# A change to a kernel

A Trainium2 kernel in raw Bass. Each change is traced through the code before it is run; then its result is given, and at the end why.

## The inputs

From the reference program:

~~~python
D_MODEL = 1024
BATCH = 1
SEQ = 256
DEPTH = 1
MLA_HEADS = 8
QK_NOPE_DIM = 64
QK_ROPE_DIM = 32
QK_HEAD_DIM = QK_NOPE_DIM + QK_ROPE_DIM
V_HEAD_DIM = 64
Q_LORA_RANK = 256
KV_LORA_RANK = 128
ROPE_THETA = 10000.0
Q_BLOCK = 128
MLA_OUT = MLA_HEADS * V_HEAD_DIM
MLA_IN = Q_LORA_RANK + KV_LORA_RANK + QK_ROPE_DIM
RWKV_HEADS = 8
RWKV_HEAD_DIM = 64
RWKV_DIM = RWKV_HEADS * RWKV_HEAD_DIM
DECAY_LORA = 64
ICLR_LORA = 64
VRES_LORA = 32
GATE_LORA = 128
RWKV_GN_EPS = 64e-5
RWKV_IN = 3 * RWKV_DIM + DECAY_LORA + ICLR_LORA + GATE_LORA
N_IN = MLA_IN + RWKV_IN
MIX_DIM = MLA_OUT + RWKV_DIM
N_EXPERTS = 32
TOP_K = 4
D_FF_EXPERT = D_MODEL
SWIGLU_LIMIT = 7.0
SWIGLU_ALPHA = 1.702
EXPERT_BLOCK = 128
DEEPNORM_ALPHA = (2 * DEPTH) ** 0.25
DEEPNORM_BETA = (8 * DEPTH) ** -0.25
LN_EPS = 1e-5
RMS_EPS = 1e-6
DEPTH_2 = 2
D_MIX = D_MODEL
HEAD_DIM = 64
FOX_WIDTH = D_MIX // 4
DIL_WIDTH = D_MIX // 4
HGRN_WIDTH = D_MIX // 2
FOX_HEADS = FOX_WIDTH // HEAD_DIM
HGRN_EXPAND = 128
def setup_inputs(seed=0):
    out = dict(first_inputs(seed))
    for name, value in second_inputs(seed + 1).items():
        if name != "x":
            out[name + "_2"] = value
    return out
def setup_inputs(seed=0):
    import zlib
    import numpy as np
    out = dict(_drawn_inputs(seed))
    spreads = {}
    factors = {'q_norm_g': 3.226,
     'kv_norm_g': 3.079,
     'mla_out_g': 2.913,
     'rwkv_w2': 4.918,
     'rwkv_a2': 3.145,
     'rwkv_k_k': 5.948,
     'rwkv_k_a': 5.257,
     'rwkv_gn_g': 4.098,
     'rwkv_gn_b': 4.517,
     'router_b': 3.451,
     'exp_b1': 7.83,
     'exp_b2': 5.177,
     'ffn1_norm_2': 4.718,
     'mix_norm_2': 4.033,
     'hgrn_lower_bounds_2': 32.443,
     'hgrn_out_norm_2': 24.764,
     'ffn2_norm_2': 5.658,
     'final_norm_2': 8.212}
    for name, (base, spread) in spreads.items():
        noise = np.random.default_rng([zlib.crc32(name.encode()), seed]).standard_normal(out[name].shape)
        drawn = base * np.exp(spread * noise) if base else spread * noise
        out[name] = jnp.asarray(drawn.astype(out[name].dtype))
    for name, factor in factors.items():
        out[name] = (out[name] * factor).astype(out[name].dtype)
    return out
~~~

## The kernel

This version passes the check below. Parts that the changes do not touch are left out, as marked.

~~~python
from contextlib import ExitStack
import numpy as np
import concourse.bass as bass
from concourse import mybir
ALU = mybir.AluOpType
ACT = mybir.ActivationFunctionType
F32 = mybir.dt.float32
F32R = mybir.dt.float32r
I32 = mybir.dt.int32
U8 = mybir.dt.uint8
AX_X = mybir.AxisListType.X
P = 128
T = 256
# ... lines 14 to 17 left out
HEADS = 8
# ... lines 19 to 21 left out
RW = 512
HP = RW // P
RWT = 14
CH = 64
NCH = T // CH
EXP_M05 = float(np.exp(-0.5))
# ... lines 28 to 36 left out
RING = 12
RING2 = 4
SLOT = 2048
ADA_UNITS, IN_UNITS = 24, 8
WO_SLOTS = (11, 8, 9)
EXPERT_UNITS = 12
FFN_UNITS, MIX_UNITS, WOUT_UNITS = 33, 14, 4
LAYER_UNITS = 2 * FFN_UNITS + MIX_UNITS + WOUT_UNITS
ADA_THIRD = ADA_UNITS // 3
ORDER = ([("ada0", n, n) for n in range(ADA_THIRD)] + [("in", n, (8 + n) % RING) for n in range(IN_UNITS)]
         + [("ada1", n, (n + 4) % 8) for n in range(ADA_THIRD)] + [("ada2", n, (n + 4) % 8) for n in range(ADA_THIRD)]
         + [("wo", n, slot) for n, slot in enumerate(WO_SLOTS)])
UNIT = {(kind, n): u for u, (kind, n, _) in enumerate(ORDER)}
SLOT_OF = [slot for _, _, slot in ORDER]
U_EXP = len(ORDER)
SCRATCH = 8
# ... lines 53 to 66 left out
def shape_constants():
    i = np.arange(P)
    f = np.float32
    base, rwkv = {}, {}
# ... lines 71 to 108 left out
    row, col = i[:, None] % CH, np.arange(CH)[None]
# ... lines 110 to 115 left out
    rwkv["no_start"] = np.tile((np.arange(HP * T) % CH != 0), (P, 1))
# ... lines 117 to 121 left out
    at, where = 0, {}
    for name, a in parts.items():
        where[name] = (at, a.shape[1])
# ... lines 125 to 136 left out
    at, out = base, {}
# ... lines 138 to 147 left out
        self.engine, self.sem, self.own, self.count = engine, sem, own, {}
    def tell(self, ins, name):
        self.count[name] = self.count.get(name, 0) + 1
        ins.then_inc(self.sem(name), 1)
    def step(self, ins, name=None):
        name = name or self.own
        self.tell(ins, name)
        self.engine.wait_ge(self.sem(name), self.count[name])
# ... lines 156 to 164 left out
    def sem(self, name):
        return self.pool[self.names.setdefault(name, len(self.names))]
# ... lines 167 to 173 left out
def build(nc, A, out, stop=None):
    with ExitStack() as ctx:
        names = {}
        def sb(name, shape, dt=F32, where=ctx, align=32):
            names[name] = names.get(name, 0) + 1
            if names[name] > 1:
                name = f"{name}_{names[name]}"
            return where.enter_context(nc.sbuf_tensor(name, shape, dt, align_bytes=align))
        xT = sb("xT", [P, DC, T])
        hT = sb("hT", [P, DC, T])
# ... lines 184 to 187 left out
        ring = sb("ring", [P, RING, SLOT], where=to_experts, align=1024)
        bank = [ctx.enter_context(nc.psum_tensor(f"bank{i}", [P, 512], F32)) for i in range(8)]
        loaded = [ctx.enter_context(nc.semaphore(f"slot_loaded{i}")) for i in range(RING)]
# ... lines 191 to 195 left out
        used = ctx.enter_context(nc.semaphore("ring_units_used"))
        used_down = ctx.enter_context(nc.semaphore("down_units_used"))
        loaded_odd = [ctx.enter_context(nc.semaphore(f"odd_slot_loaded{i}")) for i in range(8)]
# ... lines 199 to 201 left out
        ident, ones, heads64 = const("ident"), const("ones"), const("heads64")
        def par(name, c=0, n=1):
            return params[:, AT[name] + c:AT[name] + c + n]
        def slot3(k, c):
            return ring[:, k, :].rearrange("p (c n) -> p c n", c=c)
        def load_unit(sp, kind, n, src, c=None):
# ... lines 208 to 219 left out
        def sum_ada(pe, third, b, units=range(ADA_THIRD)):
            for n in units:
                unit_ready(pe, f"ada{third}", n)
                for j in range(4):
                    ins = nc.tensor.matmul(b[32 * j:32 * j + 32, :], c_wide[:, n, :], ring[:, unit_slot(f"ada{third}", n), 512 * j:512 * j + 512],
                                           start=(n == 0), stop=(n == ADA_THIRD - 1), skip_group_check=True)
                ins.then_inc(used, 1)
            return ins
        def turned_columns(tiles):
            return tiles.rearrange("p (k j x) -> p j k x", k=4, j=4)[:, :, :, 0]
# ... lines 230 to 238 left out
        ps = sb("ps", [P, RWT, T], where=block1)
        c_wide = sb("c_wide", [P, DC, 32], where=block1)
        mod_rows = sb("mod_rows", [P, 512], where=block1)
# ... lines 242 to 271 left out
        with ExitStack() as c1, Stage(nc, pool) as S:
            x_in = ps[:, 0:2 * D // T, :].rearrange("p (a c) t -> p a (c t)", a=TT)
            rows = sb("param_rows", [P, 2, P], where=c1)
# ... lines 275 to 290 left out
            roots = sb("latent_roots", [P, 2, T], where=c1)
# ... lines 292 to 306 left out
            def tile_low(dve, n):
                dve.wait_ge(sem("high_ready"), n + 1)
                nc.vector.tensor_tensor(w_parts[1][:, n % 3, :, :], tile_weights(n), w_parts[0][:, n % 3, :, :].bitcast(F32),
                                        ALU.subtract).then_inc(sem("low_ready"), 1)
            @S.block.sync
            def _(sp):
                sp.dma_start(rows[:, :, :], A["param_rows"].rearrange("(a p) d -> p a d", p=P)).then_inc(sem("rows_loaded"), 16)
# ... lines 314 to 318 left out
                for n in range(IN_UNITS):
                    at = 0 if n == 0 else 416 + 256 * (n - 1)
                    load_unit(sp, "in", n, cols8(A["w_in"][0], at), DC)
                    if n == 0:
                        sp.dma_start(base[:, FIRST:BASE_N], A["const_base"][:, FIRST:BASE_N]).then_inc(sem("tables_loaded"), 16)
                        sp.dma_start(posi[turn_rows, :], A["positions"].to_broadcast([P - NOPE, T])).then_inc(sem("tables_loaded"), 16)
# ... lines 325 to 332 left out
            def _(act):
# ... lines 334 to 341 left out
                act.wait_ge(used, UNIT[("ada0", ADA_THIRD - 1)] + 1)
# ... lines 343 to 349 left out
                for n in range(N_TILES):
# ... lines 351 to 353 left out
                    if n < N_MLA:
                        dst = (kv_lat[:, :], k_rot[turn_rows, :], q_lat[:, 0, :], q_lat[:, 1, :])[n]
                        src = bank[n][turn_rows, 0:T] if n == 1 else bank[n][:, 0:T]
# ... lines 357 to 380 left out
            def _(dve):
# ... lines 382 to 408 left out
                dve.wait_ge(sem("mod_turned"), 1)
                dst, bias = mod_third(0)
# ... lines 411 to 454 left out
            def _(pe):
                pe.wait_ge(sem("base_loaded"), 16)
                pe.wait_ge(sem("rows_loaded"), 16)
                nc.tensor.transpose(bank[1][:, 0:N_B], rows[0:N_B, 1, :], ident[0:N_B, 0:N_B]).then_inc(sem("params_turned"), 1)
                nc.tensor.transpose(bank[0][:, 0:N_A], rows[0:N_A, 0, :], ident[0:N_A, 0:N_A]).then_inc(sem("params_turned"), 1)
# ... lines 460 to 468 left out
                pe.wait_ge(sem("mod_rows_ready"), 1)
                for k in range(4):
                    ins = nc.tensor.transpose(bank[3][:, P * k:P * k + P], mod_rows[:, P * k:P * k + P], ident)
                ins.then_inc(sem("mod_turned"), 1)
                for n in range(N_TILES):
# ... lines 474 to 476 left out
                    if n == 6:
# ... lines 478 to 480 left out
                        nc.tensor.matmul(bank[6][:, T:2 * T], ones, squares[:, 2, :], start=True, stop=True).then_inc(sem("latent_sums"), 1)
                    for k, (w, h) in enumerate(parts_of([part[:, n % 3, :, :] for part in w_parts], h_parts)):
                        for c in range(DC):
# ... lines 484 to 486 left out
                            if k == 0 and c == 0 and n >= 4 and n % 2 == 0:
                                ins.then_inc(used, 1)
                    ins.then_inc(sem("tile_ready"), 1)
                pe.wait_ge(sem("tile_ready"), N_TILES)
                pe.sem_inc(used, 1)
        if stop == "inproj":
            return
# ... lines 494 to 500 stand in the diff
                    if h >= 2:
                        pe.wait_ge(sem("masked"), h - 1)
                    for a in range(TT):
                        ins = nc.tensor.matmul(bank[h % 2][:, AT_KEYS[a]:AT_KEYS[a] + KEYS[a]], lhs(h, a), rhs(h, KEYS[a]), start=True, stop=True)
                    ins.then_inc(sem("scores_ready"), 1)
                def turn(h):
                    pe.wait_ge(sem("probs_scaled"), h + 1)
                    if h >= 2:
                        pe.wait_ge(sem("turned_taken"), h - 1)
                    for j in range(3):
                        ins = nc.tensor.transpose(bank[2 + h % 2][:, P * j:P * j + P], S.probs[:, h % 2, P * j:P * j + P], ident)
                    ins.then_inc(sem("probs_turned"), 1)
                def values(h):
                    pe.wait_ge(sem("turned_taken"), h + 1)
                    if h >= 4 and h % 2 == 0:
                        pe.wait_ge(sem("out_taken"), h // 2 - 1)
                    o = bank[4 + h // 2 % 2][64 * (h % 2):64 * (h % 2) + 64, :]
                    nc.tensor.matmul(o[:, 0:T], v(h, 0), S.turned[:, h % 2, 0:T], start=True, stop=False, skip_group_check=True)
                    nc.tensor.matmul(o[:, P:T], v(h, 1), S.turned[:, h % 2, T:T + P], start=False, stop=True,
                                     skip_group_check=True).then_inc(sem("out_ready"), 1)
                scores(0)
                scores(1)
                before_turns()
                for h in range(n):
                    if h + 2 < n:
                        scores(h + 2)
# ... lines 527 to 532 stand in the diff
                def soften(h):
                    b = h % 2
# ... lines 535 to 552 left out
                    st.tell(nc.vector.tensor_copy(dst(pair), bank[4 + pair % 2][:, 0:T]), "out_taken")
# ... lines 554 to 564 left out
            def scalar(act, st, S, after_two):
                sem = S.sem
                def exps(h):
# ... lines 568 to 571 left out
                    for a in range(TT):
                        at = slice(AT_KEYS[a], AT_KEYS[a] + KEYS[a])
                        st.tell(nc.scalar.activation(S.probs[:, b, at], S.masked[:, b, at], ACT.Exp, bias=S.shift[:, b, a:a + 1],
                                                     scale=scale, accum_out=S.den[:, b, a:a + 1]), "probs_ready")
# ... lines 576 to 586 left out
        def attention_buffers(S, where):
# ... lines 588 to 590 left out
            S.peak = sb("peak", [P, 2, TT], where=where)
            S.shift = sb("shift", [P, 2, TT], where=where)
# ... lines 593 to 601 stand in the diff
            PAIRS = HEADS // 2
            def heads_of(i):
                return slice(2 * i, 2 * i + 2)
# ... lines 605 to 612 left out
            def _(pe):
                def pair(i):
                    if i >= 2:
                        pe.wait_ge(sem("q_taken"), i - 1)
# ... lines 617 to 631 left out
                def before_turns():
                    other_pairs()
                    pe.wait_ge(sem("v_taken"), TT)
                    pe.wait_ge(sem("k_taken"), PAIRS)
# ... lines 636 to 657 stand in the diff
                def take(i):
                    act.wait_ge(sem("q_ready"), i + 1)
                    st.tell(nc.scalar.activation(q_all[:, heads_of(i), :], pairs_of(bank[6 + i % 2][:, :]), ACT.Copy), "q_taken")
                    act.wait_ge(sem("k_ready"), i + 1)
                    st.tell(nc.scalar.activation(k_all[0:NOPE, heads_of(i), :], pairs_of(bank[4 + i % 2][0:NOPE, :]), ACT.Copy), "k_taken")
# ... lines 663 to 682 stand in the diff
                def rotate(i):
                    dve.wait_ge(sem("q_taken"), i + 1)
                    own, partner, turned = (b[r, heads_of(i), :] for b, r in ((q_all, own_rows), (q_all, partner_rows), (tmp, own_rows)))
                    nc.vector.tensor_tensor(turned, partner, tab[partner_rows, 3:4, :].to_broadcast([ROPE, 2, T]), ALU.mult)
                    st.step(nc.vector.tensor_tensor(own, own, tab[own_rows, 2:3, :].to_broadcast([ROPE, 2, T]), ALU.mult))
                    st.tell(nc.vector.tensor_tensor(own, own, turned, ALU.add), "rotated")
                def after_softening(h):
                    if h < PAIRS:
                        rotate(h)
                    if h == 1:
# ... lines 693 to 707 stand in the diff
        rwkv = block1.enter_context(ExitStack())
        rc = sb("rwkv_const", [P, RWKV_N], where=rwkv)
        alpha_rho = sb("alpha_rho", [P, HP, 2, T], where=rwkv)
        beta = sb("beta", [P, HP, T], where=rwkv)
        gate = sb("gate", [P, HP, T], where=rwkv)
# ... lines 713 to 718 stand in the diff
        kappa = ps[:, 4:8, :]
        ring_scratch = [ring[:, SCRATCH + j // 2, 1024 * (j % 2):1024 * (j % 2) + 1024] for j in range(8)]
        def rconst(name):
            at, n = RWKV_AT[name]
            return rc[:, at:at + n]
        def flat(ap):
# ... lines 725 to 733 stand in the diff
                sp.dma_start(wo_first[:, :, :], wo_rows(0)).then_inc(wo_first_loaded, 16)
                for n in range(ADA_THIRD):
                    load_ada(sp, 2, n)
            @S.block.tensor
            def _(pe):
                pe.wait_ge(recurrence_in, 48)
                for m in range(HP):
                    nc.tensor.matmul(bank[m // 2][:, T * (m % 2):T * (m % 2) + T], lora[0:64, P * m:P * m + P], ps[0:64, 12, :],
                                     start=True, stop=True).then_inc(sem("decay_ready"), 1)
# ... lines 743 to 778 stand in the diff
                for m in range(HP):
                    act.wait_ge(sem("decay_ready"), m // 2 * 2 + 2)
                    ins = nc.scalar.activation(sig[:, T * m:T * m + T], bank[m // 2][:, T * (m % 2):T * (m % 2) + T], ACT.Sigmoid,
                                               bias=par("rwkv_w0", m))
                st.tell(ins, "acts_done")
                for m in range(HP):
                    act.wait_ge(sem("iclr_ready"), m // 2 * 2 + 2)
# ... lines 786 to 801 stand in the diff
                    st.tell(nc.scalar.activation(nat[:, which, n % 2, :], bank[n % 4][:, :], ACT.Copy), "nat_taken")
# ... lines 803 to 836 stand in the diff
        NS = HP * 2 * TT
        with ExitStack() as c5, Stage(nc, pool) as S:
            sem = S.sem
            lt_a3, a2_a4 = (ring[:, SCRATCH + j, :].rearrange("p (s x t) -> p s x t", s=NS, x=2) for j in range(2))
# ... lines 841 to 845 left out
            us = w_kv_flat[:, 0:2 * RW].rearrange("p (a x y i) -> p a x y i", a=TT, x=HP, y=2)
            ta_t = sb("ta_t", [P, HP, T], where=c5)
            step_m = sb("step_m", [P, NCH, HP, P], where=c5)
            state = sb("state", [P, 2, HP, 64], where=c5)
# ... lines 850 to 855 stand in the diff
                return slice(P * hp + 64 * h2, P * hp + 64 * h2 + 64)
            def tokens(a, ph):
                return slice(P * a + CH * ph, P * a + CH * ph + CH)
# ... lines 859 to 864 left out
            def _(sp):
                sp.wait_ge(sem("ta_ready"), 1)
                load_unit(sp, "wo", 0, wo_rows(1), 2)
                for n in range(0, 8, 2):
                    k = (n + 4) % 8
                    sp.wait_ge(used, UNIT[("ada2", n + 1)] + 1)
                    sp.dma_start(ring[:, k:k + 2, :], up_rows(0, k)).then_inc(loaded[k], 16)
# ... lines 872 to 882 left out
            def _(pe):
# ... lines 884 to 981 left out
                for hp in range(HP):
                    for a in range(TT):
# ... lines 984 to 989 left out
                        for h2 in range(2):
                            for ph in range(2):
                                r = half_rows(ph)
# ... lines 993 to 998 stand in the diff
                    pe.wait_ge(sem("state_ready"), c)
                    for hp in range(HP):
# ... lines 1001 to 1005 left out
                pe.wait_ge(sem("states_ready"), 2 * (NCH - 1))
# ... lines 1007 to 1014 left out
                for ph in range(2):
                    for hp in range(HP):
                        for a in range(TT):
                            c = 2 * a + ph
                            at = CH * (2 * hp + a)
# ... lines 1020 to 1025 stand in the diff
                pe.wait_ge(sem("u_taken"), 2)
                for hp in range(HP):
                    for a in range(TT):
                        at = CH * (2 * hp + a)
# ... lines 1030 to 1041 left out
            def _(act):
                st = Steps(act, sem, "act_step")
                for h2 in range(2):
                    rows, other = half_rows(h2), half_rows(1 - h2)
# ... lines 1046 to 1048 left out
                nc.scalar.activation(states[:, 0, :, :], ident[:, None, :].to_broadcast([P, HP, P]), ACT.Copy, scale=0.0).then_inc(sem("cleared"), 1)
                for n in range(len(LEVELS)):
                    for q in range(2):
# ... lines 1052 to 1055 left out
                            act.wait_ge(sem("inv_ready"), q + 1)
                        st.tell(nc.scalar.activation(xs[:, 8 * q:8 * q + 8, :], bank[q][:, :].rearrange("p (s t) -> p s t", t=CH), ACT.Copy), "x_taken")
# ... lines 1058 to 1063 stand in the diff
                act.wait_ge(sem("cleared"), 1)
                act.wait_ge(sem("m_ready"), 1)
                for ph in range(2):
                    for h2 in range(2):
                        rows = half_rows(h2)
                        for a in range(TT):
# ... lines 1070 to 1075 stand in the diff
                        rows = half_rows(h2)
                        st.tell(nc.scalar.activation(states[rows, c, :, rows], state[rows, c % 2, :, :], ACT.Copy), "states_ready")
                act.wait_ge(used, UNIT[("ada2", ADA_THIRD - 1)] + 1)
# ... lines 1079 to 1082 left out
            def _(dve):
# ... lines 1084 to 1101 left out
                    st.step(nc.vector.tensor_tensor(inv_t[:, part, :], inv_t[:, part, :], eight("same"), ALU.add), "inv_ready")
# ... lines 1103 to 1105 left out
                    st.step(nc.vector.tensor_tensor(inv[:, part, :], inv[:, part, :], eight("same"), ALU.add), "inv_grown")
                mask(a2_a4, 3, 0, 6)
                for n, b in enumerate(LEVELS):
# ... lines 1109 to 1121 left out
                    if n == KAPPA_LEVEL + 2:
                        for m in range(HP):
                            nc.vector.tensor_scalar(gate[:, m, :], gate[:, m, :], par("rwkv_gn_g", m), None, ALU.mult)
# ... lines 1125 to 1130 stand in the diff
                        dve.wait_ge(sem("m_state"), c)
# ... lines 1132 to 1137 stand in the diff
                        ins = nc.vector.tensor_tensor(us[:, a, :, h2, :], bank[4 + a][:, :].rearrange("p (h x i) -> p h x i", h=HP, x=2)[:, :, h2, :],
                                                      za[:, 8 * h2 + a:8 * h2 + a + 7:2, 64:P], ALU.add)
                    st.tell(ins, "u_taken")
                dve.wait_ge(sem("mod_turned"), 1)
                dst, bias = mod_third(2)
# ... lines 1143 to 1148 left out
        with ExitStack() as c6, Stage(nc, pool) as S:
            sem = S.sem
            o = hT[:, 4:8, :]
            sq = sb("sq", [P, HP, T], where=c6)
# ... lines 1153 to 1159 left out
            def _(pe):
# ... lines 1161 to 1166 left out
                for j in range(2):
                    nc.tensor.matmul(bank[4 + j][:, :], heads64, pairs[j], start=True, stop=True).then_inc(sem("means"), 1)
# ... lines 1169 to 1172 left out
                for j in range(2):
                    pe.wait_ge(sem("squares"), j + 1)
                    nc.tensor.matmul(bank[6 + j][:, :], heads64, square_pairs[j], start=True, stop=True).then_inc(sem("vars"), 1)
# ... lines 1176 to 1179 left out
                for j in range(2):
                    pe.wait_ge(sem("roots"), j + 1)
                    ins = mix(6 + j)
                ins.then_inc(used, 1)
            @S.block.scalar
            def _(act):
                for j in range(2):
                    act.wait_ge(sem("centered"), j + 1)
                    nc.scalar.activation(square_pairs[j], pairs[j], ACT.Square).then_inc(sem("squares"), 1)
                for j in range(2):
                    act.wait_ge(sem("vars"), j + 1)
                    nc.scalar.activation(square_pairs[j], bank[6 + j][:, :], ACT.Sqrt, bias=64e-5, scale=1.0 / 64).then_inc(sem("roots"), 1)
            @S.block.vector
            def _(dve):
# ... lines 1194 to 1200 left out
                for j in range(2):
                    dve.wait_ge(sem("roots"), j + 1)
# ... lines 1203 to 1209 left out
        def layer_norm(S, x, root, sq, banks, total=None):
            sem = S.sem
            mean, var = bank[banks[0]][:, 0:T], bank[banks[1]][:, 0:T]
            def tensor(pe):
                if total is not None:
                    pe.wait_ge(sem("x_added"), 1)
                    nc.tensor.matmul(mean, ones, total, start=True, stop=True).then_inc(sem("mean_ready"), 1)
                else:
                    for c in range(DC):
                        pe.wait_ge(sem("x_ready"), c + 1)
                        ins = nc.tensor.matmul(mean, ones, x[:, c, :], start=(c == 0), stop=(c == DC - 1))
                    ins.then_inc(sem("mean_ready"), 1)
                for c in range(DC):
                    if c % 2 == 0:
                        pe.wait_ge(sem("squares"), c // 2 + 1)
                    ins = nc.tensor.matmul(var, ones, sq[:, c, :], start=(c == 0), stop=(c == DC - 1))
                ins.then_inc(sem("var_ready"), 1)
            def scalar(act):
                for j in range(4):
                    act.wait_ge(sem("centered"), j + 1)
                    nc.scalar.activation(sq[:, 2 * j:2 * j + 2, :], x[:, 2 * j:2 * j + 2, :], ACT.Square).then_inc(sem("squares"), 1)
                act.wait_ge(sem("var_ready"), 1)
                nc.scalar.activation(root, var, ACT.Sqrt, bias=1e-5, scale=1.0 / D).then_inc(sem("root_ready"), 1)
# ... lines 1233 to 1250 left out
        with ExitStack() as c7, Stage(nc, pool) as S:
            sem = S.sem
            sq = h_nat[:, :, :].rearrange("p a (c t) -> p (a c) t", t=T)
            root = sb("root", [P, T], where=c7)
# ... lines 1255 to 1274 left out
            def _(sp):
# ... lines 1276 to 1278 left out
                for n in (2, 3, 0, 1):
                    if 8 + n in WO_SLOTS:
                        sp.wait_ge(used, UNIT[("wo", WO_SLOTS.index(8 + n))] + 1)
# ... lines 1282 to 1284 left out
            def _(pe):
# ... lines 1286 to 1294 left out
                pe.sem_inc(used, 2)
# ... lines 1296 to 1419 left out
        PAIRS = E // 2
        LAST = PAIRS - 1
        with ExitStack() as c8:
# ... lines 1423 to 1432 left out
            with nc.Fori(0, n_passes) as p, Stage(nc, pool) as S:
                sem = S.sem
                @S.block.sync
                def _(sp):
                    def load_up(e, side):
                        for k in range(0, 8, 2):
                            sp.wait_ge(used, p * (8 * E) + (e * 8 + (U_EXP - 16 + k + 2)))
                            dst, done = ((ring, loaded), (ring_odd, loaded_odd))[side]
                            sp.dma_start(dst[:, k:k + 2, :], up_rows(e % E if isinstance(e, int) else e, k)).then_inc(done[k], 16)
                    def load_down(e):
                        for k in range(4):
                            sp.wait_ge(used_down, p * (4 * E) + (e * 4 + (k + 1 - 4)))
                            src = A["exp_w2"][0, 0 if isinstance(e, int) and e == E else e, T * k:T * k + T, :]
# ... lines 1446 to 1454 left out
                    for k in range(8):
                        sp.wait_ge(used, p * (8 * E) + (8 * E + (U_EXP - 16 + k + 1)))
                        src = A["exp_w2"][0, E - 2 + k // 4, T * (k % 4):T * (k % 4) + T, :]
# ... lines 1458 to 1717 left out
        def load2(sp, u):
# ... lines 1719 to 1721 left out
            dst = ring2[:, u % RING2, :]
            if n < FFN_UNITS or n >= U_FFN2:
                which = "ffn1" if n < FFN_UNITS else "ffn2"
                mat, g = ffn_unit(n if n < FFN_UNITS else n - U_FFN2)
                w = A[f"{which}_w_{mat}_2"]
                if mat == "down":
                    dst = dst.rearrange("p (x n) -> p x n", x=2)
                    src = w[L, T * g:T * g + T, :].rearrange("(x p) n -> p x n", p=P)
                else:
                    dst = dst.rearrange("p (c n) -> p c n", c=DC)
                    src = w[L, :, T * g:T * g + T].rearrange("(c p) n -> p c n", p=P)
            else:
                dst = dst.rearrange("p (c n) -> p c n", c=DC)
# ... lines 1735 to 1748 left out
        root = sb("root", [P, T])
# ... lines 1750 to 1825 left out
                nc.scalar.activation(root[:, :], total, ACT.Sqrt, bias=1e-6, scale=1.0 / D).then_inc(sem(f + "root"), 1)
            def turn_root(dve):
                dve.wait_ge(sem(f + "root"), 1)
# ... lines 1829 to 1847 left out
            def tensor(pe):
                pe.wait_ge(sem("halves_added"), 2)
                for c in range(2):
                    ins = nc.tensor.matmul(mean, ones, halves[:, c, :], start=(c == 0), stop=(c == 1))
                ins.then_inc(sem("mean_ready"), 1)
                for c in range(4):
                    pe.wait_ge(sem("pairs_added"), c // 2 + 1)
                    ins = nc.tensor.matmul(var, ones, squares[:, 4 * (c // 2) + c % 2, :], start=(c == 0), stop=(c == 3))
                ins.then_inc(sem("var_ready"), 1)
# ... lines 1857 to 1907 left out
        def ffn(S, f, L, base_unit, norm_name, first, flip, update, after, tables=None, opens=None):
# ... lines 1909 to 2143 left out
                def turn(h):
                    pe.wait_ge(sem(f + "probs_scaled"), h + 1)
                    if h:
                        pe.wait_ge(sem(f + "turned_taken"), h)
                    for j in range(3):
                        ins = nc.tensor.transpose(bk[4][:, P * j:P * j + P], probs[:, h % 2, P * j:P * j + P], ident)
                    ins.then_inc(sem(f + "probs_turned"), 1)
# ... lines 2151 to 2168 left out
                        pe.wait_ge(sem(f + "factors"), n)
# ... lines 2170 to 2179 left out
                    pe.wait_ge(sem(f + "factors"), NLEV)
# ... lines 2181 to 2422 left out
                        st.step(nc.vector.tensor_tensor(q_, q_, prev, ALU.mult), f + "factors")
# ... lines 2424 to 2435 left out
                        st.step(nc.vector.tensor_tensor(k4[:, :, 0, :], k4[:, :, 0, :], halves[:, :, 1:2].to_broadcast([P, blocks, b]), ALU.mult), f + "factors")
# ... lines 2437 to 2544 left out
                        ins = nc.vector.tensor_scalar(part_[:, :, :], const("ones")[:, 0:DC].unsqueeze(2).to_broadcast([P, DC, FOX_ROWS]), 0.0, None, ALU.mult)
# ... lines 2546 to 2629 left out
    rows = np.zeros((2 * P, P), np.float32)
# ... lines 2631 to 2636 left out
def kernel(**inputs):
# ... lines 2638 to 2646 left out
    A = {n: nc.dram_tensor(f"in_{n}_dram", a.shape, mybir.dt.from_np(a.dtype), kind="ExternalInput").ap()
# ... lines 2648 to 2652 left out
~~~

## The check

Each version is built for the chip and then run in the instruction-level simulator with its race detector on. The run must end, and the outputs must be finite and agree with the reference within bounds. A version can fail by a data race, a semaphore race, a deadlock, NaN or inf, wrong values, a read of memory that it has not written, or a refusal by the build. The simulator fills memory that was never written with NaN and refuses most reads of bytes that still belong to an earlier tile. The race detector takes semaphore waits and drains, with what follows from them, as order. Queue order serves between TensorE's matmuls and transposes, except in the row-tile case below; on another engine it does not order a compute instruction's write after an earlier compute instruction's read, whatever the distance. It also counts as data races, when nothing orders them, two engines on one PSUM bank and 32-partition quadrant, reads included; two matmuls from different row tiles of one tiling mode into one bank and quadrant; and two Pool instructions in which different Q7 cores both read or both write the same 16 partitions, the cores being counted from each operand's start partition. A wait on an engine's compute instruction covers its earlier compute instructions. Most reads of SBUF or PSUM bytes last written under another tensor's name are refused, padding included.

## Change 1, to the kernel above

~~~diff
--- before.py
+++ after.py
@@ -494,7 +494,7 @@
         KEYS = (P, T)
         AT_KEYS = (0, P)
         def attention(n, scale):
-            def tensor(pe, S, lhs, rhs, v, queries_ready, before_turns):
+            def tensor(pe, S, lhs, rhs, v, queries_ready, before_turns, aside):
                 sem = S.sem
                 def scores(h):
                     queries_ready(h)
@@ -527,6 +527,7 @@
                     if h:
                         values(h - 1)
                     turn(h)
+                    aside(h)
                 values(n - 1)
             def vector(dve, st, S, mask, dst, after_softening):
                 sem = S.sem
@@ -593,9 +594,8 @@
             S.den = sb("den", [P, 2, TT], where=where)
         with ExitStack() as c3, Stage(nc, pool) as S:
             sem = S.sem
-            sq = sb("sq", [P, 4, T], where=c3)
-            root = sb("root", [P, T], where=c3)
-            kk_raw, kk_root = ring[:, SCRATCH + 3, 0:1024], ring[:, SCRATCH + 3, 1024:2048]
+            kk_squares = ring[:, SCRATCH + 3, 1024:2048]
+            key_norm, spread = ring[:, SCRATCH + 3, 0:T], ring[:, SCRATCH + 3, T:T + RW]
             v_nat = sb("v_nat", [P, TT, HEADS * VDIM], where=c3)
             attention_buffers(S, c3)
             att_pe, att_dve, att_act = attention(HEADS, float(QK ** -0.5))
@@ -636,22 +636,22 @@
                 def queries_ready(h):
                     pe.wait_ge(sem("rotated"), h // 2 + 1)
                     pe.wait_ge(sem("k_taken"), h // 2 + 1)
+                def aside(h):
+                    if h == 0:
+                        pe.wait_ge(sem("q_taken"), PAIRS)
+                        pe.wait_ge(sem("kk_squares"), 1)
+                        for m in range(HP):
+                            ins = nc.tensor.matmul(bank[7][32 * m:32 * m + 32, 0:T], heads64[:, 48:80], kk_squares[:, T * m:T * m + T],
+                                                   start=True, stop=True)
+                        ins.then_inc(sem("kk_sums"), 1)
+                    sum_ada(pe, 1, bank[6], range(h, h + 1))
                 pair(0)
                 pair(1)
                 att_pe(pe, S,
                        lambda h, a: q_all[0:QK, h, P * a:P * a + P],
                        lambda h, keys: k_all[:, h, 0:keys],
                        lambda h, a: v_nat[:, a, VDIM * h:VDIM * h + VDIM],
-                       queries_ready, before_turns)
-                pe.wait_ge(sem("out_squares"), 1)
-                pe.wait_ge(sem("q_taken"), PAIRS)
-                for c in range(4):
-                    ins = nc.tensor.matmul(bank[6][:, 0:T], ones, sq[:, c, :], start=(c == 0), stop=(c == 3))
-                ins.then_inc(sem("sums"), 1)
-                pe.wait_ge(sem("kk_squares"), 1)
-                pe.wait_ge(sem("out_taken"), PAIRS)
-                for j in range(2):
-                    nc.tensor.matmul(bank[5 + 2 * j][:, :], heads64, kk_root[:, 512 * j:512 * j + 512], start=True, stop=True).then_inc(sem("kk_sums"), 1)
+                       queries_ready, before_turns, aside)
             @S.block.scalar
             def _(act):
                 st = Steps(act, sem, "act_step")
@@ -663,20 +663,18 @@
                 def take_others():
                     for i in range(2, PAIRS):
                         take(i)
+                    for m in range(HP):
+                        ins = nc.scalar.activation(kk_squares[:, T * m:T * m + T], ps[:, 4 + m, :], ACT.Square, scale=par("rwkv_k_k", m))
+                    st.tell(ins, "kk_squares")
                 nc.scalar.activation(ps[0:64, 12, :], ps[0:64, 12, :], ACT.Tanh)
                 nc.scalar.activation(ps[:, 13, :], ps[:, 13, :], ACT.Sigmoid)
                 for i in range(2):
                     take(i)
                 att_act(act, st, S, take_others)
-                act.wait_ge(sem("out_taken"), PAIRS)
-                st.tell(nc.scalar.activation(sq[:, :, :], hT[:, 0:4, :], ACT.Square), "out_squares")
-                act.wait_ge(sem("kk_made"), 1)
-                st.tell(nc.scalar.activation(kk_root, kk_raw, ACT.Square), "kk_squares")
-                act.wait_ge(sem("sums"), 1)
-                st.tell(nc.scalar.activation(root[:, :], bank[6][:, 0:T], ACT.Sqrt, bias=1e-6, scale=1.0 / 512), "roots")
-                act.wait_ge(sem("kk_sums"), 2)
-                for j in range(2):
-                    nc.scalar.activation(kk_root[:, 512 * j:512 * j + 512], bank[5 + 2 * j][:, :], ACT.Sqrt)
+                act.wait_ge(sem("kk_sums"), 1)
+                nc.scalar.activation(key_norm, bank[7][:, 0:T], ACT.Sqrt)
+                act.wait_ge(used, UNIT[("ada1", ADA_THIRD - 1)] + 1)
+                nc.scalar.activation(mod_rows[:, :], bank[6][:, :], ACT.Copy)
             @S.block.vector
             def _(dve):
                 st = Steps(dve, sem, "dve_step")
@@ -693,15 +691,9 @@
                         for a in range(TT):
                             dve.wait_ge(sem("v_ready"), a + 1)
                             st.tell(nc.vector.tensor_copy(v_nat[:, a, :], bank[2 + a][:, :]), "v_taken")
+                nc.vector.tensor_copy(spread.rearrange("p (n j) -> p n j", j=64), ident[:, 0:P:16].unsqueeze(2).to_broadcast([P, HEADS, 64]))
                 rotate(0)
                 att_dve(dve, st, S, const("causal3"), lambda pair: hT[:, pair, :], after_softening)
-                for m in range(HP):
-                    ins = nc.vector.tensor_scalar(kk_raw[:, T * m:T * m + T], ps[:, 4 + m, :], par("rwkv_k_k", m), None, ALU.mult)
-                st.tell(ins, "kk_made")
-                dve.wait_ge(sem("roots"), 1)
-                st.step(nc.vector.reciprocal(root[:, :], root[:, :]))
-                for c in range(4):
-                    nc.vector.scalar_tensor_tensor(hT[:, c, :], hT[:, c, :], par("mla_out_g", c), root[:, :], ALU.mult, ALU.mult)
         if stop == "mla":
             return
         mla.close()
@@ -713,6 +705,7 @@
         bonus = sb("bonus", [P, HP, T], where=rwkv)
         nat = sb("nat", [P, 4, TT, RW], where=rwkv)
         chunk_decay = sb("chunk_decay", [P, HP, NCH], where=rwkv)
+        one_less_ka = sb("one_less_ka", [P, HP], where=rwkv)
         wo_first = sb("wo_first", [P, 2, D], where=rwkv)
         def wo_rows(n):
             return A["w_o"][0][T * n:T * n + T, :].rearrange("(c p) n -> p c n", p=P)
@@ -725,9 +718,13 @@
             return ap.rearrange("p a t -> p (a t)")
         with ExitStack() as c4, Stage(nc, pool) as S:
             sem = S.sem
-            sig, csum, iclr, e2, e0, e1, kk, sq = ring_scratch
+            sig, csum, iclr, e2 = ring_scratch[0:4]
+            key_norm, spread, kk = ring_scratch[6][:, 0:T], ring_scratch[6][:, T:T + RW], ring_scratch[7]
+            decays = ring[:, SCRATCH + 2, 0:NCH * HP * (CH + 1)].rearrange("p (h c t) -> p h c t", h=HP, c=NCH)
+            factor, rk = flat(beta[:, :, :]), hT[:, 4:8, :]
             r, k, v = ps[:, 0:4, :], ps[:, 4:8, :], ps[:, 8:12, :]
             three = lambda ap: ap.rearrange("p (a t) -> p a t", t=T)
+            in_chunks = lambda ap: ap.rearrange("p h (c t) -> p h c t", c=NCH)
             @S.block.sync
             def _(sp):
                 sp.dma_start(rc[:, :], A["const_rwkv"]).then_inc(sem("const_loaded"), 16)
@@ -743,36 +740,36 @@
                 for m in range(HP):
                     nc.tensor.matmul(bank[2 + m // 2][:, T * (m % 2):T * (m % 2) + T], lora[64:128, P * m:P * m + P], ps[64:128, 12, :],
                                      start=True, stop=True).then_inc(sem("iclr_ready"), 1)
+                pe.wait_ge(sem("norm_inverted"), 1)
+                for m in range(HP):
+                    ins = nc.tensor.matmul(bank[6 + m // 2][:, T * (m % 2):T * (m % 2) + T], spread[:, P * m:P * m + P], key_norm, start=True, stop=True)
+                ins.then_inc(sem("norm_spread"), 1)
                 for m in range(HP):
                     ins = nc.tensor.matmul(bank[4 + m // 2][:, T * (m % 2):T * (m % 2) + T], g2[:, P * m:P * m + P], ps[:, 13, :],
                                            start=True, stop=True)
                 ins.then_inc(sem("gate_ready"), 1)
-                sum_ada(pe, 1, bank[6])
+                def turn(n, src):
+                    for m in range(HP):
+                        ins = nc.tensor.transpose(bank[n % 4][:, P * m:P * m + P], src(m)[:, P * (n % 2):P * (n % 2) + P], ident)
+                    ins.then_inc(sem("nat_ready"), 1)
+                pe.wait_ge(sem("acts_done"), 2)
+                for n in range(2):
+                    turn(n, lambda m: v[:, m, :])
+                pe.wait_ge(sem("gate_taken"), 1)
+                for k in range(4):
+                    ins = nc.tensor.transpose(bank[4][:, P * k:P * k + P], mod_rows[:, P * k:P * k + P], ident)
+                ins.then_inc(sem("mod_turned"), 1)
                 pe.wait_ge(sem("rk_ready"), 1)
-                pe.wait_ge(sem("gate_taken"), 1)
                 for j in range(2):
-                    ins = nc.tensor.matmul(bank[4 + j][:, :], heads64, sq[:, 512 * j:512 * j + 512], start=True, stop=True)
+                    ins = nc.tensor.matmul(bank[6 + j][:, :], heads64, flat(rk[:, 2 * j:2 * j + 2, :]), start=True, stop=True)
                 ins.then_inc(sem("bonus_ready"), 1)
-                order = [(3, lambda m: v[:, m, :], None), (0, lambda m: alpha_rho[:, m, 0, :], 1), (1, lambda m: beta[:, m, :], 2),
-                         (2, lambda m: kappa[:, m, :], 3)]
-                n = 0
-                for which, src, need in order:
-                    if need:
-                        pe.wait_ge(sem("factors"), need)
+                for which, src in enumerate((lambda m: alpha_rho[:, m, 0, :], lambda m: beta[:, m, :], lambda m: kappa[:, m, :])):
+                    pe.wait_ge(sem("factors"), which + 1)
                     for a in range(TT):
-                        if n == 0:
-                            pe.wait_ge(sem("acts_done"), 2)
+                        n = 2 + 2 * which + a
                         if n >= 4:
                             pe.wait_ge(sem("nat_taken"), n - 3)
-                        for m in range(HP):
-                            ins = nc.tensor.transpose(bank[n % 4][:, P * m:P * m + P], src(m)[:, P * a:P * a + P], ident)
-                        ins.then_inc(sem("nat_ready"), 1)
-                        n += 1
-                    if which == 3:
-                        pe.wait_ge(sem("mod_rows_ready"), 1)
-                        for k in range(4):
-                            ins = nc.tensor.transpose(bank[7][:, P * k:P * k + P], mod_rows[:, P * k:P * k + P], ident)
-                        ins.then_inc(sem("mod_turned"), 1)
+                        turn(n, src)
             @S.block.scalar
             def _(act):
                 st = Steps(act, sem, "act_step")
@@ -786,16 +783,19 @@
                     ins = nc.scalar.activation(iclr[:, T * m:T * m + T], bank[2 + m // 2][:, T * (m % 2):T * (m % 2) + T], ACT.Sigmoid,
                                                bias=par("rwkv_a0", m))
                 st.tell(ins, "acts_done")
+                act.wait_ge(sem("bias_made"), 1)
+                act.wait_ge(sem("acts_done"), 2)
+                for m in range(HP):
+                    ins = nc.scalar.activation(factor[:, T * m:T * m + T], iclr[:, T * m:T * m + T], ACT.Identity, bias=one_less_ka[:, m:m + 1],
+                                               scale=par("rwkv_k_a", m))
+                st.tell(ins, "factor_ready")
                 act.wait_ge(sem("gate_ready"), 1)
                 for j in range(2):
                     ins = nc.scalar.activation(flat(gate[:, 2 * j:2 * j + 2, :]), bank[4 + j][:, :], ACT.Copy)
                 st.tell(ins, "gate_taken")
-                act.wait_ge(used, UNIT[("ada1", ADA_THIRD - 1)] + 1)
-                st.tell(nc.scalar.activation(mod_rows[:, :], bank[6][:, :], ACT.Copy), "mod_rows_ready")
-                act.wait_ge(sem("csum_ready"), 2)
-                st.tell(nc.scalar.activation(e1, csum, ACT.Exp, scale=-EXP_M05), "exps")
+                act.wait_ge(sem("csum_ready"), 1)
+                st.tell(nc.scalar.activation(decays[:, :, :, 1:CH + 1], in_chunks(three(csum)), ACT.Exp, scale=-EXP_M05), "exps")
                 st.tell(nc.scalar.activation(e2, csum, ACT.Exp, scale=EXP_M05), "exps")
-                st.tell(nc.scalar.activation(e0, e0, ACT.Exp, scale=-EXP_M05), "exps")
                 for n in range(8):
                     which = (3, 0, 1, 2)[n // 2]
                     act.wait_ge(sem("nat_ready"), n + 1)
@@ -803,34 +803,39 @@
             @S.block.vector
             def _(dve):
                 st = Steps(dve, sem, "dve_step")
-                st.step(nc.vector.tensor_scalar(sq, sq, 1e-12, None, ALU.max))
-                st.step(nc.vector.reciprocal(sq, sq))
-                st.step(nc.vector.tensor_tensor(kk, kk, sq, ALU.mult))
+                st.step(nc.vector.tensor_scalar(key_norm, key_norm, 1e-12, None, ALU.max))
+                st.tell(nc.vector.reciprocal(key_norm, key_norm), "norm_inverted")
+                st.tell(nc.vector.tensor_scalar(one_less_ka[:, :], par("rwkv_k_a", 0, HP), -1.0, 1.0, ALU.mult, ALU.add), "bias_made")
+                nc.vector.memset(decays[:, :, :, 0:1], 1.0)
                 dve.wait_ge(sem("const_loaded"), 16)
                 dve.wait_ge(sem("acts_done"), 1)
-                st.step(nc.vector.tensor_tensor_scan(csum, rconst("no_start"), sig, 0.0, ALU.mult, ALU.add), "csum_ready")
-                st.step(nc.vector.tensor_tensor(e0, csum, sig, ALU.subtract), "csum_ready")
-                dve.wait_ge(sem("acts_done"), 2)
+                st.tell(nc.vector.tensor_tensor_scan(csum, rconst("no_start"), sig, 0.0, ALU.mult, ALU.add), "csum_ready")
+                dve.wait_ge(sem("norm_spread"), 1)
                 for m in range(HP):
-                    ins = nc.vector.tensor_scalar(beta[:, m, :], iclr[:, T * m:T * m + T], 1.0, par("rwkv_k_a", m), ALU.subtract, ALU.mult)
-                st.step(ins)
-                st.step(nc.vector.scalar_tensor_tensor(flat(k), flat(beta[:, :, :]), 1.0, flat(k), ALU.add, ALU.mult))
+                    ins = nc.vector.scalar_tensor_tensor(kk[:, T * m:T * m + T], k[:, m, :], par("rwkv_k_k", m),
+                                                         bank[6 + m // 2][:, T * (m % 2):T * (m % 2) + T], ALU.mult, ALU.mult)
+                st.tell(ins, "kk_ready")
+                dve.wait_ge(sem("kk_ready"), 1)
+                dve.wait_ge(sem("factor_ready"), 1)
+                st.step(nc.vector.tensor_tensor(flat(k), flat(k), factor, ALU.mult))
                 for m in range(HP):
-                    ins = nc.vector.scalar_tensor_tensor(sq[:, T * m:T * m + T], r[:, m, :], par("rwkv_r_k", m), k[:, m, :], ALU.mult, ALU.mult)
+                    ins = nc.vector.scalar_tensor_tensor(rk[:, m, :], r[:, m, :], par("rwkv_r_k", m), k[:, m, :], ALU.mult, ALU.mult)
                 st.tell(ins, "rk_ready")
-                dve.wait_ge(sem("exps"), 3)
-                st.tell(nc.vector.scalar_tensor_tensor(alpha_rho[:, :, 0, :], three(kk), -1.0, three(e0), ALU.mult, ALU.mult), "factors")
+                dve.wait_ge(sem("exps"), 1)
+                st.tell(nc.vector.scalar_tensor_tensor(in_chunks(alpha_rho[:, :, 0, :]), in_chunks(three(kk)), -1.0, decays[:, :, :, 0:CH],
+                                                       ALU.mult, ALU.mult), "factors")
                 st.step(nc.vector.tensor_tensor(kk, kk, iclr, ALU.mult))
+                dve.wait_ge(sem("exps"), 2)
                 st.tell(nc.vector.tensor_tensor(flat(beta[:, :, :]), kk, e2, ALU.mult), "factors")
                 st.tell(nc.vector.tensor_tensor(flat(k), flat(k), e2, ALU.mult), "factors")
-                nc.vector.tensor_tensor(alpha_rho[:, :, 1, :], r, three(e1), ALU.mult)
-                nc.vector.tensor_copy(chunk_decay[:, :, :], three(e1)[:, :, CH - 1:T:CH])
+                nc.vector.tensor_tensor(in_chunks(alpha_rho[:, :, 1, :]), in_chunks(r), decays[:, :, :, 1:CH + 1], ALU.mult)
+                nc.vector.tensor_copy(chunk_decay[:, :, :], decays[:, :, :, CH])
                 dve.wait_ge(sem("bonus_ready"), 1)
                 for j in range(2):
-                    nc.vector.tensor_tensor(flat(bonus[:, 2 * j:2 * j + 2, :]), bank[4 + j][:, :], flat(v[:, 2 * j:2 * j + 2, :]), ALU.mult)
+                    nc.vector.tensor_tensor(bonus[:, 2 * j:2 * j + 2, :].rearrange("p a t -> p (a t)"), bank[6 + j][:, :], flat(v[:, 2 * j:2 * j + 2, :]), ALU.mult)
                 dve.wait_ge(sem("mod_turned"), 1)
                 dst, bias = mod_third(1)
-                st.step(nc.vector.tensor_tensor(dst, turned_columns(bank[7][:, :]), bias, ALU.add))
+                st.step(nc.vector.tensor_tensor(dst, turned_columns(bank[4][:, :]), bias, ALU.add))
                 nc.vector.tensor_scalar(mod[:, 16:24], mod[:, 16:24], 1.0, None, ALU.add)
         if stop == "rwkv_prep":
             return
@@ -850,6 +855,7 @@
             states = sb("states", [P, NCH, HP, P], where=c5)
             LEVELS = (2, 4, 8, 16, 32)
             KAPPA_LEVEL = 1
+            out_squares, out_root = ps[:, 0:4, :], ps[:, 12, :]
             def system(h2, hp, a):
                 return 8 * h2 + 2 * hp + a
             def head_cols(h2, hp):
@@ -993,6 +999,8 @@
                                 ins = nc.tensor.matmul(bank[ph][half_rows(h2), at:at + 64], nat[r, 2, a, head_cols(h2, hp)],
                                                        nat[r, 3, a, head_cols(h2, hp)], start=False, stop=False, skip_group_check=True)
                 ins.then_inc(sem("n_ready"), 1)
+                pe.wait_ge(sem("out_squares_added"), 2)
+                nc.tensor.matmul(bank[3][:, 0:T], ones, out_squares[:, 0, :], start=True, stop=True).then_inc(sem("out_sum"), 1)
                 sum_ada(pe, 2, bank[2], range(0, 4))
                 pe.wait_ge(sem("m_taken"), 4)
                 for c in range(1, NCH - 1):
@@ -1020,6 +1028,7 @@
                             nc.tensor.matmul(bank[6 + ph][:, at:at + CH], states[:, c, hp, :], alpha_rho[:, hp, 1, CH * c:CH * c + CH],
                                              start=(hp == 0 and a == 0), stop=False, skip_group_check=True)
                 pe.wait_ge(sem("mod_rows_ready"), 1)
+                pe.wait_ge(sem("out_root"), 1)
                 for k in range(4):
                     ins = nc.tensor.transpose(bank[3][:, P * k:P * k + P], mod_rows[:, P * k:P * k + P], ident)
                 ins.then_inc(sem("mod_turned"), 1)
@@ -1058,6 +1067,7 @@
                 for q in range(2):
                     act.wait_ge(sem("a2v_ready"), q + 1)
                     st.tell(nc.scalar.activation(flat(a2v[:, 8 * q:8 * q + 8, :]), bank[6 + q][:, :], ACT.Copy), "a2v_taken")
+                st.tell(nc.scalar.activation(out_squares, hT[:, 0:4, :], ACT.Square), "out_squares")
                 act.wait_ge(sem("ta_ready"), 1)
                 for ph in range(2):
                     st.tell(nc.scalar.activation(chunks(ta_t[:, :, :], ph), bank[4 + ph][:, :].rearrange("p (s t) -> p s t", t=CH), ACT.Copy), "ta_taken")
@@ -1070,6 +1080,8 @@
                             ins = nc.scalar.activation(step_m[rows, 2 * a + ph, :, rows],
                                                        bank[6 + ph][rows, T * a:T * a + T].rearrange("p (h j) -> p h j", h=HP), ACT.Copy)
                         st.tell(ins, "m_taken")
+                act.wait_ge(sem("out_sum"), 1)
+                st.tell(nc.scalar.activation(out_root, bank[3][:, 0:T], ACT.Sqrt, bias=1e-6, scale=1.0 / 512), "out_root")
                 for c in range(1, NCH):
                     act.wait_ge(sem("state_ready"), c)
                     for h2 in range(2):
@@ -1125,6 +1137,9 @@
                 for k in range(4):
                     dve.wait_ge(sem("za_ready"), k + 1)
                     st.tell(nc.vector.tensor_copy(flat(za[:, 4 * k:4 * k + 4, :]), bank[k][:, :]), "za_taken")
+                dve.wait_ge(sem("out_squares"), 1)
+                for n in (2, 1):
+                    st.step(nc.vector.tensor_tensor(out_squares[:, 0:n, :], out_squares[:, 0:n, :], out_squares[:, n:2 * n, :], ALU.add), "out_squares_added")
                 dve.wait_ge(sem("n_ready"), 1)
                 for c in range(NCH - 1):
                     if c:
@@ -1132,6 +1147,10 @@
                         dve.wait_ge(sem("states_ready"), 2 * (c - 1))
                     st.tell(nc.vector.tensor_tensor(state[:, (c + 1) % 2, :, :], bank[c % 2][:, T * (c // 2):T * (c // 2) + T].rearrange("p (h i) -> p h i", h=HP),
                                                     chunk_decay[:, :, c:c + 1].to_broadcast([P, HP, 64]), ALU.mult), "state_ready")
+                dve.wait_ge(sem("out_root"), 1)
+                st.step(nc.vector.reciprocal(out_root, out_root))
+                for c in range(4):
+                    nc.vector.scalar_tensor_tensor(hT[:, c, :], hT[:, c, :], par("mla_out_g", c), out_root, ALU.mult, ALU.mult)
                 for a in range(TT):
                     dve.wait_ge(sem("u_ready"), a + 1)
                     for h2 in range(2):
~~~

### Trace

1. Hunks in order.
- `attention` gains `aside`, called after each `turn(h)`.
- c3 drops `sq`, `root`, `kk_raw`. It adds `kk_squares` (ring slot 11, 1024:2048), `key_norm` (0:256) and `spread` (256:768).
- c3 PE: kk sums into bank 7 in four 32-row column tiles; ada1 sums into bank 6, one unit per head.
- c3 ACT: squares move into `take_others`; root from bank 7; `mod_rows` from bank 6.
- c3 DVE: writes `spread`; the MLA output norm is removed.
- c4: `one_less_ka`, `decays` (slot 10), `factor` (in `beta`), `rk` (`hT[:, 4:8]`); norms spread into banks 6/7, `mod_rows` turned into bank 4, bonus in banks 6/7.
- c5: output norm through `ps[:, 0:4]`, `ps[:, 12]` and bank 3.

2. Do the compact norms carry the right heads? `heads64[:, 48:80]` gives 16 columns of the first 64 rows, then 16 of the second. So bank 7 rows 32m..32m+15 hold head 2m and rows 32m+16..32m+31 hold head 2m+1. `ident[:, 0:P:16]` is [128, 8] and puts a one at row 16n for head n, repeated 64 times. For m=0, output rows 0..63 take row 0 and rows 64..127 take row 16. For m=3 they take rows 96 and 112, heads 6 and 7. All 128 rows of `key_norm` are written, so no NaN meets a zero of `spread`.

3. Is bank 7 free in c3? Query pairs use `bank[6 + i % 2]`, and `aside(0)` waits `q_taken` at 4. Scores use banks 0/1, turns 2/3, values 4/5. The four matmuls have K=128 and output starts 0, 32, 64, 96, so each clears only its own quadrant. ACT reads after `kk_sums`, and nothing writes bank 7 later in the stage.

4. Could `aside(0)` deadlock? It waits `kk_squares`, which ACT tells right after `take(3)`. `before_turns` already waits `k_taken` at `PAIRS`, which comes from that same take. Between the take and the squares ACT has no wait, so this wait adds no cycle.

5. ada1: `range(h, h+1)` for h=0..7 covers eight units, start at n=0, stop at n=7. Each adds one to `used`, in the old order after "in". ACT waits the full count before reading bank 6. The loads are not in c4, whose sync block prints only constants, `wo_first` and ada2, so they come earlier; their exact lines are left out. Each unit is guarded by `unit_ready`.

6. Slot 11 bytes: `kk_squares` is read by PE, `key_norm` and `spread` are disjoint from it, and all are views of `ring`. c4 addresses them as `ring_scratch[6]` at 0:256 and 256:768, the same bytes. `kk` reuses 1024:2048 after the stage closes. Whether an omitted c3 buffer lies in slot 11 earlier is not printed.

7. c4 PE banks. Decay uses 0/1, iclr 2/3, gate 4/5, spread norms 6/7. Value turns n=0,1 go to banks 0/1 after `acts_done` 2, which covers both sigmoid reads. Later n=2+2·which+a runs 2..7: n=4 waits `nat_taken` 1, n=7 waits 4. ACT's (3,0,1,2) order matches v, alpha, beta, kappa. Turned `mod_rows` enter bank 4 after `gate_taken`. Bonus enters 6/7 after `rk_ready`, which follows the DVE kk reads of those banks on the same engine.

8. Is the new k factor right and ordered? ACT computes `k_a*iclr + (1 - k_a)`, equal to the old 1 + (iclr−1)·k_a. It waits `bias_made` and its own `acts_done` 2. DVE waits `kk_ready` before overwriting `k`, since kk read it, and `factor_ready` before reading `beta`. The `st.step` on k separates the factor read from the later `beta` write. The rk read of k and its later rewrite have the `kk*iclr` step between them.

9. `decays`: 4·4·65 = 1040 floats, inside slot 10's 2048. Column 0 is one, columns 1..64 are exp(−c·csum). Taking 0:64 gives the exclusive decay (first token 1), 1:65 the inclusive one, column 64 the chunk decay. The memset precedes `csum_ready`, on which ACT waits. Before the alpha read, the k step also covers it. Patterns have three free dimensions. `dve.wait_ge(sem("exps"), 1)` covers the first exp and 2 covers `e2`.

10. Alpha reads `kk` and the next DVE instruction overwrites `kk` with only a `tell` between. Is that a write-after-read race under the stated rule? The pair is in the same order in the earlier version, which is stated to pass; the view `in_chunks(three(kk))` walks the 1024 elements of `kk` in the same order. The Trainium skill's page on the Vector engine describes a pipeline flush as a start-to-start gap and not a visibility fence, so it does not settle it. This remains a residual risk, not a new pair.

11. c5 sums. `for n in (2, 1)` adds blocks 2:4 onto 0:2, then 1 onto 0, each a `step`, giving `out_squares_added` 2. The ACT squares read `hT[:, 0:4]` before DVE scales it, ordered by `out_squares`. The scale 1/512 and bias 1e-6 are kept.

12. Bank 3: DVE's `za` copies read banks 0..3 before its adds, so the PE wait at `out_squares_added` 2 covers the bank-3 read. ACT's root reads it, and the later `mod_rows` transposes wait `out_root` 1. Omitted PE lines between might touch bank 3, but the old transposes had only `mod_rows_ready` before them.

13. Cycle in c5? ACT squares sit before the `ta_ready` wait and need only a2v. DVE adds need those and `za_ready`. PE issues `out_sum` before waiting `m_taken` 4; ACT waits `out_sum` after telling the fourth `m_taken`. Then ACT serves `state_ready`, and DVE waits `out_root` only after its state loop. The chain closes forwards.

14. `ps[:, 0:4]` held r, already folded into `alpha_rho`, and `ps[:, 12]` the LoRA input, finished in c4. Lines naming other c5 aliases are left out. `rk` in `hT[:, 4:8]` holds no printed live data until c5 writes `o`. `one_less_ka` adds 16 bytes per partition before padding.

15. Forecast: no printed line yields a fault. The riskiest new access is the bank 3 sum and root between two users, closed by `pe.wait_ge(sem("out_squares_added"), 2)` before it and `pe.wait_ge(sem("out_root"), 1)` after it. What remains is unseen aliasing of `ps` or slot 11, and the size of the semaphore pool.

Verdict before the run: it passes the check (chance of passing: 80 in 100).

### Result

The version passed the check. It also gave the right result on a Trainium2 chip.

## Why change 1 passed

A near version failed with a data race:

~~~text
PsumBankConflict: PSUM bank conflict (core 0): PE WRITE(bank6) and the earlier PE WRITE(bank6) both use PSUM bank 6, partitions 0-31, and nothing orders them: the earlier instruction is PE instruction #616 and engine PE is only synchronized with PE instructions through #607. PSUM collision: two Tensor Engine matmuls from different row tiles (stationary operands at SBUF partitions 0 and 32, tiling mode 32x128) write the same PSUM bank quadrant (partitions 0-127 and 0-127) without ordering. The PE array runs different row tiles of one tiling mode concurrently; on trn2 this is NRT error 1004 (PSUM_COLLISION) at 4 or more fp32 columns per matmul and silently wrong sums at 1-2 columns.
[cut]
~~~

From that version to this one (the hunks that bear on the fault; 3 others are left out):

~~~diff
--- before.py
+++ after.py
@@ -596,5 +596,5 @@
             sem = S.sem
             kk_squares = ring[:, SCRATCH + 3, 1024:2048]
-            key_norm, spread = ring[:, SCRATCH + 3, 0:T], ring[:, SCRATCH + 3, T:T + P]
+            key_norm, spread = ring[:, SCRATCH + 3, 0:T], ring[:, SCRATCH + 3, T:T + RW]
             v_nat = sb("v_nat", [P, TT, HEADS * VDIM], where=c3)
             attention_buffers(S, c3)
@@ -692,8 +692,5 @@
                             dve.wait_ge(sem("v_ready"), a + 1)
                             st.tell(nc.vector.tensor_copy(v_nat[:, a, :], bank[2 + a][:, :]), "v_taken")
-                for m in range(HP):
-                    rows = slice(32 * m, 32 * m + 32)
-                    nc.vector.tensor_copy(spread[rows, :].rearrange("p (x j) -> p x j", x=2),
-                                          ident[rows, 32 * m:32 * m + 32:16].unsqueeze(2).to_broadcast([32, 2, 64]))
+                nc.vector.tensor_copy(spread.rearrange("p (n j) -> p n j", j=64), ident[:, 0:P:16].unsqueeze(2).to_broadcast([P, HEADS, 64]))
                 rotate(0)
                 att_dve(dve, st, S, const("causal3"), lambda pair: hT[:, pair, :], after_softening)
@@ -723,5 +720,5 @@
             sem = S.sem
             sig, csum, iclr, e2 = ring_scratch[0:4]
-            key_norm, spread, kk = ring_scratch[6][:, 0:T], ring_scratch[6][:, T:T + P], ring_scratch[7]
+            key_norm, spread, kk = ring_scratch[6][:, 0:T], ring_scratch[6][:, T:T + RW], ring_scratch[7]
             decays = ring[:, SCRATCH + 2, 0:NCH * HP * (CH + 1)].rearrange("p (h c t) -> p h c t", h=HP, c=NCH)
             factor, rk = flat(beta[:, :, :]), hT[:, 4:8, :]
@@ -746,6 +743,5 @@
                 pe.wait_ge(sem("norm_inverted"), 1)
                 for m in range(HP):
-                    ins = nc.tensor.matmul(bank[6 + m // 2][:, T * (m % 2):T * (m % 2) + T], spread[32 * m:32 * m + 32, :],
-                                           key_norm[32 * m:32 * m + 32, :], start=True, stop=True)
+                    ins = nc.tensor.matmul(bank[6 + m // 2][:, T * (m % 2):T * (m % 2) + T], spread[:, P * m:P * m + P], key_norm, start=True, stop=True)
                 ins.then_inc(sem("norm_spread"), 1)
                 for m in range(HP):
~~~

The riskiest place is the spreading of the inverted norms in the RWKV preparation stage, where `m` = 0 and 1 write bank 6 and `m` = 2 and 3 write bank 7. The line that keeps it right is `spread[:, P * m:P * m + P], key_norm`. Both operands take all 128 partitions, so every matmul is a full-height tile and TensorE queue order serves. The selection is done by zeros. `spread` is 512 wide, filled from `ident[:, 0:P:16]`, and column block `m` has ones only in rows 32m and 32m+16.

The near version sliced `spread[32 * m:32 * m + 32, :]` and `key_norm[32 * m:32 * m + 32, :]`. Its first two matmuls had stationary operands at partitions 0 and 32 and wrote different columns of bank 6, all four quadrants. The message reports exactly that: bank 6, partitions 0 and 32, tiling mode 32x128. The rule is in the check, the message and the Trainium skill's PSUM page: different row tiles of one tiling mode may not write one bank and quadrant unordered. Each matmul writes 256 columns, well above the 4 at which the message gives error 1004 on trn2. That near version on a chip: not run.

The column-tiled sums into bank 7 are a different case: K is 128 and each output has its own quadrant.

The trace in hindsight. The forecast was right. Step 2 reached the deciding lines and showed that full-height selection gives the right heads without NaN. Neither it nor step 7 asked whether the four matmuls share a row tile, which is the point that separates this version from the near one; step 3 tested tiling only for the sums in bank 7. Step 15 therefore names bank 3 as the riskiest access.

The pass settles for the checker the doubts of step 15 about aliasing and the semaphore pool, and that of step 10 about overwriting `kk` after the alpha read, though no printed wait between those two explains it. Steps 5, 6, 12 and 14 rested partly on left-out lines.

To carry over. When small-K matmuls are added that share a PSUM bank and quadrant, check the start partition and height of the stationary operand: when nothing orders them, slices at partitions 0 and 32 in one tiling mode are different row tiles and race even in different columns, while full-height operands padded with zeros stay in queue order.
